# A change to a kernel

A Trainium2 kernel in raw Bass. Each change is traced through the code before it is run; then its result is given, and at the end why.

## The inputs

From the reference program:

~~~python
D_MODEL = 1024
BATCH = 1
SEQ = 512
DEPTH = 2
DEC_BATCH = 8
DEC_SEQ = 4
PAST_LEN = 4096
PAGE_SIZE = 128
HEAD_DIM = 64
GROUP_W = D_MODEL // 4
N_GH = GROUP_W // HEAD_DIM
D_MIX = 4 * GROUP_W
N_MEM = 256
XA_HEADS = 4
XA_HEAD_DIM = D_MODEL // XA_HEADS
D_FF = 4 * D_MODEL
CONV_W = 4
RGLRU_C = 8.0
RW_DECAY_RANK = D_MODEL // 16
RW_A_RANK = D_MODEL // 16
RW_GATE_RANK = D_MODEL // 8
RWKV_W = 3 * GROUP_W + RW_DECAY_RANK + RW_A_RANK + RW_GATE_RANK
MLSTM_W = 4 * GROUP_W + 2 * N_GH
RET_W = 4 * GROUP_W
RGLRU_W = 2 * GROUP_W
N_IN = MLSTM_W + RET_W + RGLRU_W + RWKV_W
CHUNK = 64
ROPE_BASE = 10000.0
ALPHA = (2.0 * DEPTH) ** 0.25
BETA = (8.0 * DEPTH) ** -0.25
LN_EPS = 1e-5
HEAD_EPS = 1e-6
RWKV_GN_EPS = 64e-5
kernel_name = 'hymba_mlstm_retnet_rglru_rwkv7_decoder_step'
F32 = jnp.float32
~~~

The reference program's inputs, by name, type and shape:

~~~text
x_prompt: float32 [1, 512, 1024]
x_sample: float32 [8, 4, 1024]
state_mlstm_C: float32 [2, 8, 4, 64, 64]
state_mlstm_n: float32 [2, 8, 4, 64]
state_mlstm_m: float32 [2, 8, 4]
state_ret: float32 [2, 8, 4, 64, 64]
state_rglru_h: float32 [2, 8, 256]
state_rglru_conv: float32 [2, 8, 3, 256]
state_rwkv_S: float32 [2, 8, 4, 64, 64]
state_rwkv_shift: float32 [2, 8, 1024]
cache_mem_k: float32 [2, 8, 256, 4, 256]
cache_mem_v: float32 [2, 8, 256, 4, 256]
mem_prompt: float32 [1, 256, 1024]
ln_in_g: float32 [1024]
ln_in_b: float32 [1024]
w_in: float32 [2, 1024, 3592]
mlstm_b_i: float32 [2, 4]
mlstm_b_f: float32 [2, 4]
mlstm_g: float32 [2, 256]
ret_g: float32 [2, 256]
conv_w: float32 [2, 4, 256]
conv_b: float32 [2, 256]
rg_w_a: float32 [2, 4, 64, 64]
rg_b_a: float32 [2, 256]
rg_w_x: float32 [2, 4, 64, 64]
rg_b_x: float32 [2, 256]
rg_lam: float32 [2, 256]
rwkv_mu: float32 [2, 1024]
rwkv_w0: float32 [2, 256]
rwkv_w2: float32 [2, 64, 256]
rwkv_a0: float32 [2, 256]
rwkv_a2: float32 [2, 64, 256]
rwkv_g2: float32 [2, 128, 256]
rwkv_k_k: float32 [2, 256]
rwkv_k_a: float32 [2, 256]
rwkv_r_k: float32 [2, 4, 64]
rwkv_lnx_g: float32 [2, 256]
rwkv_lnx_b: float32 [2, 256]
w_out: float32 [2, 1024, 1024]
ln1_g: float32 [2, 1024]
ln1_b: float32 [2, 1024]
xa_wq: float32 [2, 1024, 1024]
xa_wk: float32 [2, 1024, 1024]
xa_wv: float32 [2, 1024, 1024]
xa_wo: float32 [2, 1024, 1024]
ln2_g: float32 [2, 1024]
ln2_b: float32 [2, 1024]
w_up: float32 [2, 1024, 4096]
w_down: float32 [2, 4096, 1024]
ln3_g: float32 [2, 1024]
ln3_b: float32 [2, 1024]
~~~

## The kernel

This version passes the check below. Parts that the changes do not touch are left out, as marked.

~~~python
from contextlib import ExitStack
import concourse.bass as bass
from concourse import mybir
F32 = mybir.dt.float32
ALU = mybir.AluOpType
ACT = mybir.ActivationFunctionType
AX = mybir.AxisListType
P = 128
D = 1024
KC = D // P
DEPTH = 2
SEQ = 512
NB = 8
TS = 4
NS = NB * TS
# ... lines 16 to 21 left out
W512 = 512
# ... lines 23 to 38 left out
SLABS_IN = [(2056, 16), (2568, 20), (3080, 24), (0, 0), (512, 4), (1032, 8), (1544, 12)]
# ... lines 40 to 47 left out
def constants():
# ... lines 49 to 51 left out
    c["ident"] = np.eye(P)
# ... lines 53 to 76 left out
    ds = np.zeros((P, H, NS))
    ds[:NS] = np.where((seq_same & (js <= ts))[:, None, :],
                       np.exp(np.maximum(ts - js, 0)[:, None, :] * lg[None, :, None]), 0.0)
    c["decay_s"] = ds.reshape(P, H * NS)
# ... lines 81 to 96 left out
    sp = np.zeros((P, 2, P))
# ... lines 98 to 132 left out
    def up(self, ins, name, by=1):
        ins.then_inc(self[name], by)
        self.count[name] += by
        return self.count[name]
# ... lines 137 to 139 left out
class Banks:
    def __init__(self, sig, psum):
        self.sig, self.psum = sig, psum
# ... lines 143 to 146 left out
    def begin(self, pe, key, b):
        assert key not in self.turn, key
        if self.uses[b]:
            pe.wait_ge(self.sig[f"free{b}"], self.uses[b])
        self.uses[b] += 1
        self.turn[key] = (b, self.uses[b])
        return self.psum[:, b, :]
    def filled(self, ins, key):
        ins.then_inc(self.sig[f"full{self.turn[key][0]}"], 1)
    def take(self, eng, key):
        b, n = self.turn[key]
        eng.wait_ge(self.sig[f"full{b}"], n)
        return self.psum[:, b, :]
    def give(self, ins, key):
        ins.then_inc(self.sig[f"free{self.turn[key][0]}"], 1)
# ... lines 162 to 164 left out
def build(nc, A, O, table, where):
    with ExitStack() as ctx:
        def sb(name, cols):
            return ctx.enter_context(nc.sbuf_tensor(name, [P, cols], F32))
# ... lines 169 to 172 left out
        ring = sb("ring", 2 * KC * W512)
        tmp = sb("tmp", TMP)
        sm = sb("sm", 96)
        psum = ctx.enter_context(nc.psum_tensor("psum", [P, 8, 512], F32))
# ... lines 177 to 201 left out
        wring = cols(ring, 0, 2, KC, W512)
# ... lines 203 to 205 left out
        ident = const("ident")
# ... lines 207 to 219 left out
            v.wait_ge(sig["ln_rstd"], 5 * i + T + 1)
            sig.up(v.scalar_tensor_tensor(x, x, rstd[:n, T:T + 1], lnp[:n, 1, :], ALU.mult, ALU.add), "ln_done")
        def ln_scalar(s, sig, i, T):
            n = TILES[T][1]
            s.wait_ge(sig["ln_var"], 5 * i + T + 1)
            r = rstd[:n, T:T + 1]
            s.wait_ge(sig["s"], sig.up(s.activation(r, mv[:n, T, 1:2], ACT.Ln, bias=const("eps")[:n, 3:4]), "s"))
            sig.up(s.activation(r, r, ACT.Exp, scale=-0.5), "ln_rstd")
        def turn_x_tensor(pe, bk, sig, i, T, banks):
            t0, n = TILES[T]
            pe.wait_ge(sig["ln_done"], 5 * i + T + 1)
            for g in range(2):
                ps = bk.begin(pe, ("xT", i, T, g), banks[g]).rearrange("p (c t) -> p c t", c=4)
                for c in range(4):
                    ins = pe.transpose(ps[:, c, :n], xk[:n, T, (4 * g + c) * P:(4 * g + c + 1) * P], ident[:n, :n])
                bk.filled(ins, ("xT", i, T, g))
        def turn_x_scalar(s, bk, sig, i, T):
            t0, n = TILES[T]
            for g in range(2):
                ps = bk.take(s, ("xT", i, T, g)).rearrange("p (c t) -> p c t", c=4)
                bk.give(s.activation(xTv[:, 4 * g:4 * g + 4, t0:t0 + n], ps[:, :, :n], ACT.Copy), ("xT", i, T, g))
# ... lines 241 to 246 stand in the diff
            @block.tensor
            def _(pe):
                pe.wait_ge(s0["ident"], 16)
                for T in range(5):
                    turn_x_tensor(pe, b0, s0, 0, T, (2 * (T % 2), 2 * (T % 2) + 1))
            @block.scalar
            def _(s):
                s.wait_ge(s0["ident"], 16)
                for T in range(5):
                    ln_scalar(s, s0, 0, T)
                    if T:
                        turn_x_scalar(s, b0, s0, 0, T - 1)
                turn_x_scalar(s, b0, s0, 0, 4)
            @block.vector
            def _(v):
                for T in range(5):
                    v.wait_ge(s0[f"x{T}"], 16)
                    ln_vector(v, s0, 0, T)
            @block.sync
            def _(sp):
                xp = A["x_prompt"].rearrange("a (t p) d -> p (a t) d", p=P)
                n_first = where["eps"][0] + where["eps"][1]
                sp.dma_start(xk[:, 0, :], xp[:, 0, :]).then_inc(s0["x0"], 16)
                sp.dma_start(con[:, :n_first], table[:, :n_first]).then_inc(s0["ident"], 16)
                ln_params(sp, s0, A["ln_in_g"], A["ln_in_b"])
                for T in range(1, 4):
# ... lines 273 to 279 stand in the diff
        bk = Banks(sig, psum)
        with nc.Fori(0, DEPTH) as l:
            N_ROW_DMAS = len(ROWS) + 2
            N_SMALL_W = 11
            N_OUT1 = []
            def slab_read(sp, n):
                if n < 7:
                    bk.take(sp, ("z", SLABS_IN[n][1] + 3, 1))
                elif n < 9:
                    bk.take(sp, ("wout", 4, n - 7))
                elif n < 13:
                    bk.take(sp, ("kv", n - 9, 1))
                elif n < 15:
                    bk.take(sp, ("q", 4 * (n - 13) + 3, 1))
                elif n < 17:
                    bk.take(sp, ("wo", 4, n - 15))
                elif n < 25:
                    bk.take(sp, ("up", 4 * (n - 17) + 3, 1))
                elif n % 2 == 0:
                    bk.take(sp, ("down", (n - 25) // 2, 1, 1))
                else:
                    sp.wait_ge(sig["downread"], (n - 25) // 2 + 1)
            def out_slab(sp, n):
# ... lines 303 to 312 left out
                slab_read(sp, n - 2)
                if n >= 25:
                    q, r = (n - 25) // 2, (n - 25) % 2
                    sp.dma_start(cols(ring, (n % 2) * KC * W512, 2 * KC, W256),
                                 A["w_down"][bass.ds(l, 1), r * 2 * D:(r + 1) * 2 * D, q * W256:(q + 1) * W256]
                                 .rearrange("a (c p) n -> p (a c) n", p=P)).then_inc(sig[f"slab{n % 2}"], 16)
                    return
                sp.dma_start(wring[:, n % 2], A[name][bass.ds(l, 1), r * D:(r + 1) * D, c * W512:(c + 1) * W512]
                             .rearrange("a (c p) n -> p (a c) n", p=P)).then_inc(sig[f"slab{n % 2}"], 16)
# ... lines 322 to 332 left out
            oc2 = cols(tmp, region("tmp", 36), 36)
            orow1, orow2 = prow, prow2
# ... lines 335 to 391 left out
            n0x = cols(big, 28 * NT + 1024, 2, NB, HD)
            OM0 = [0, 6, 12, 18, 24]
            T28 = z(28, 2)
            T30 = z(30, 2)
            HALVES = ((0, slice(0, NT // 2)), (1, slice(NT // 2, NT)))
            def segs(v):
                if len(v.shape) == 2:
                    return v[:, SEQ:].rearrange("p (b t) -> p b t", b=NB)
                return v[:, :, SEQ:].rearrange("p n (b t) -> p n b t", b=NB)
            def prm(name, i):
                return pc[:, ROWS[name][0] + i:ROWS[name][0] + i + 1]
            conv0 = pc2[:, 0:48].rearrange("p (b i f) -> p f b i", b=NB, i=3)
            n0c = pc2[:, 48:64].rearrange("p (b q) -> p q b", b=NB)
            h0c = pc[:, row["state_rglru_h"]].rearrange("p (b f) -> p f b", b=NB)
            sh0 = pc[:, row["state_rwkv_shift"]].rearrange("p (b f) -> p f b", b=NB)
            ZPOS = {}
            for _, f0 in SLABS_IN:
                for f in range(f0, f0 + 4):
                    ZPOS[f] = len(ZPOS)
            def z_wait(eng, *fs):
                f = max(fs, key=ZPOS.get)
# ... lines 413 to 419 stand in the diff
            def product(pe, key, bank, rhs, lhsT_list):
                n = len(lhsT_list)
                m = lhsT_list[0].shape[1]
                for part, c in HALVES:
                    b, w = bank + 2 * part, c.stop - c.start
                    ps = bk.begin(pe, key + (part,), b)
                    for k in range(n):
                        ins = pe.matmul(ps[:m, :w], lhsT_list[k], rhs(k)[:, c], start=(k == 0), stop=(k == n - 1))
                    bk.filled(ins, key + (part,))
            def x_product(pe, key, bank, lhsT_list):
                product(pe, key, bank, lambda k: xTv[:, k, :], lhsT_list)
            def drain(eng, key, fn):
                for part, c in HALVES:
                    ps = bk.take(eng, key + (part,))
                    ins = fn(ps[:, :c.stop - c.start], c)
                    bk.give(ins, key + (part,))
                    bk.given(eng, key + (part,))
            SPARE = [(n, SLABS_IN[n][1] + i, half, k) for n in (4, 5, 6) for i in range(4) for half in range(2) for k in range(KC)]
            HALF_DONE = {}
            FILL_WA, FILL_GATES, FILL_BONUS, FILL_RWKV = 16, 16, 16, 0
            FILL_OM, FILL_X, FILL_ST, FILL_SA = 2, 2, 2, 1
            FILL_ROWS, FILL_A, FILL_A2 = 32, 4, 4
            def spare_products(pe, point, count, banks):
                at = HALF_DONE.get("at", 0)
                for n, f, half, k in SPARE[at:at + count]:
                    if k == 0 and half == 0 and f == SLABS_IN[n][1]:
                        slab_pe(pe, n)
# ... lines 447 to 449 left out
                    ps = psum[:, bk.turn[("z", f, half)][0], :c.stop - c.start]
                    i = f - SLABS_IN[n][1]
                    ins = pe.matmul(ps, wring[:, n % 2, k, i * P:(i + 1) * P], xTv[:, k, c], start=(k == 0), stop=(k == KC - 1))
# ... lines 453 to 459 left out
            with nc.Block() as block:
                @block.tensor
                def _(pe):
                    def gemm(n):
                        c0, f0 = SLABS_IN[n]
                        w = slab_pe(pe, n)
# ... lines 466 to 470 left out
                    bk.filled(pe.transpose(ps[:, :N_ROWS], prow[:N_ROWS, :], ident[:N_ROWS, :N_ROWS]), ("prow",))
                    ps = bk.begin(pe, ("prow2",), 5)
                    bk.filled(pe.transpose(ps[:, :64], prow2[:64, :], ident[:64, :64]), ("prow2",))
                    pe.wait_ge(sig["Sraw"], 16 * NB)
                    for pr in range(2):
                        ps = bk.begin(pe, ("SsT", pr), 6 + pr).rearrange("p (b c) -> p b c", b=4)
                        for b4 in range(4):
                            ins = pe.transpose(ps[:, b4, :], Sraw[:, b4, 2 * pr:2 * pr + 2, :].rearrange("p a b -> p (a b)"), ident)
# ... lines 479 to 507 left out
                    bk.filled(pe.transpose(ps[:126, :P], oc1[:, :], ident), ("orow1",))
                    for T in range(5):
                        t0, n = TILES[T]
                        pe.wait_ge(sig["dfeat"], 1)
                        for i, pair in enumerate(((X2, X4), (z(ZK_D, 2), z(ZV_D, 2)))):
                            ps = bk.begin(pe, ("dtok", T, i), 4 + i).rearrange("p (a c) -> p a c", a=4)
                            for j in range(2):
                                for pr in range(2):
                                    ins = pe.transpose(ps[:n, 2 * j + pr, :], pair[j][:, pr, t0:t0 + n], ident)
# ... lines 517 to 527 left out
                        for li, m in enumerate(levels):
# ... lines 529 to 535 left out
                            for h in range(H):
                                ins = pe.matmul(ps[:n, h, :n], om[:n, h, :n], (ident if m == 1 else Dm[:, h, :])[:n, :n],
# ... lines 538 to 561 left out
                        if T < 4:
# ... lines 563 to 576 left out
                            for cc in range(2):
                                c0 = cc * 64
# ... lines 579 to 585 left out
                                for pr in range(2):
                                    ins = pe.matmul(ps[c0:c0 + 64, pr, :], WKT[:, pr, c0:c0 + 64], ST[:, pr, :],
# ... lines 588 to 592 left out
                                for pr in range(2):
                                    pe.matmul(ps2[:, pr, :], ST[:, pr, :], z(ZR_D + pr)[:, t0 + c0:t0 + c0 + 64],
                                              start=True, stop=False, skip_group_check=True)
                                    for a in range(2):
                                        h = 2 * pr + a
                                        o = ps2[a * HD:a * HD + HD, pr, :]
                                        pe.matmul(o, Dtok[:, 3, pr, a * HD:a * HD + HD], KM[:, pr, a, 1, c0:c0 + 64],
                                                  start=False, stop=False, skip_group_check=True)
                                        ins2 = pe.matmul(o, SAn[:, h, :], BM[:, pr, a, 1, c0:c0 + 64],
# ... lines 602 to 604 left out
                                for pr in range(2):
                                    san = SAn[c0:c0 + 64, 2 * pr:2 * pr + 2, :].rearrange("p a b -> p (a b)")
                                    pe.matmul(ps[:, pr, :], Dtok[c0:c0 + 64, 1, pr, :], san, start=True, stop=False)
                                    ins = pe.matmul(ps[:, pr, :], Dtok[c0:c0 + 64, 2, pr, :], Dtok[c0:c0 + 64, 3, pr, :],
                                                    start=False, stop=True)
                                bk.filled(ins, ("st", cn))
                        else:
# ... lines 612 to 621 left out
                            for pr in range(2):
                                ins = pe.transpose(ps[:NS, pr, :], Xm[:, 0, pr * NS:pr * NS + NS], ident)
# ... lines 624 to 660 left out
                            for pr in range(2):
                                ps = bk.begin(pe, ("SsB", pr), 6 + pr).rearrange("p (b c) -> p b c", b=4)
                                for b4 in range(4):
                                    ins = pe.transpose(ps[:, b4, :], SsT[:, pr, 2 * b4:2 * b4 + 2, :].rearrange("p a b -> p (a b)"),
                                                       ident)
# ... lines 666 to 668 left out
                            for pr in range(2):
                                ins = pe.transpose(ps[:, pr, :], ST[:, pr, :], ident)
# ... lines 671 to 690 left out
                    def keys_values(pre, T, bank):
# ... lines 692 to 694 left out
                        for j, f in enumerate((zk, zk + 1, zv, zv + 1)):
                            ins = pe.transpose(ps[:n, j, :], z(f)[:, t0:t0 + n], ident)
                        bk.filled(ins, (pre + "tr", T))
                    def gate_tiles(T):
                        t0, n = TILES[T]
                        ps = bk.begin(pe, ("Agc", T), 5)[:, 0:36]
                        bk.filled(pe.transpose(ps[:n, :], rows[5][0:36, t0:t0 + n], ident[:36, :36]), ("Agc", T))
# ... lines 702 to 761 left out
                        else:
                            for pr in range(2):
                                ps = bk.begin(pe, (pre + "sts", pr), (1, 4)[pr] if pre == "A" else (3, 5)[pr])
                                for a in range(2):
                                    h = 2 * pr + a
                                    pe.wait_ge(sig[pre + "vx"], h + 1)
                                    ins = pe.matmul(ps[a * HD:a * HD + HD, :], k_[:NS, pr, a * HD:a * HD + HD],
                                                    x_[:NS, h % 2, :, :].rearrange("p a b -> p (a b)"), start=True, stop=True)
                                    if a == 0:
                                        sig.up(ins, pre + "vxread")
                                bk.filled(ins, (pre + "sts", pr))
                            if pre == "A":
                                ps = bk.begin(pe, ("Ans",), 6)[:, 0:16].rearrange("p (q b) -> p q b", q=2)
                                for pr in range(2):
                                    ins = pe.matmul(ps[:, pr, :], k_[:NS, pr, :], const("own")[:NS, :], start=True, stop=True)
                                bk.filled(ins, ("Ans",))
                    pe.wait_ge(sig["rot"], 1)
                    for T in range(5):
                        keys_values("A", T, 4)
                        gate_tiles(T)
                        key_scores("A", T, 7)
                        keys_values("B", T, 5)
# ... lines 784 to 796 stand in the diff
                        after(v, ins, "v")
                    tt, stt, ts = v.tensor_tensor, v.scalar_tensor_tensor, v.tensor_scalar
                    bk.take(v, ("prow",))
                    bk.give(v.tensor_copy(pc[:, :], psum[:, 4, :N_ROWS]), ("prow",))
                    bk.take(v, ("prow2",))
                    bk.give(v.tensor_copy(pc2[:, :], psum[:, 5, :64]), ("prow2",))
                    bk.given(v, ("prow",))
                    bk.given(v, ("prow2",))
                    v.memset(SAn[:, :, :], 0.0)
                    sig.up(v.memset(ST[:, :, :], 0.0), "zeroed")
                    lam = pc[:, row["rg_lam"]]
                    sig.up(stt(lamc[:, 0, :], lam, -1.0, lam, ALU.mult, ALU.max), "lam")
                    one(ts(lamc[:, 1, :], lam, -1.0, 0.0, ALU.mult, ALU.max))
                    v.wait_ge(sig["lamln"], 1)
                    one(tt(lamc[:, 1, :], lamc[:, 1, :], lamc[:, 0, :], ALU.add))
                    ts(lamc[:, 2, :], lamc[:, 1, :], -8.0, None, ALU.mult)
                    sig.up(ts(lamc[:, 1, :], lamc[:, 1, :], 8.0, None, ALU.mult), "lamc")
                    one(ts(omka[:, :], pc[:, row["rwkv_k_a"]], -1.0, 1.0, ALU.mult, ALU.add))
                    z_wait(v, 19)
                    v.tensor_copy(oc1[:, 72:78].rearrange("p (i f) -> p f i", i=3), z(ZX_C, 2)[:, :, SEQ - 3:SEQ])
                    for f in range(2):
                        v.tensor_copy(oc1[:, 78:126].rearrange("p (b i f) -> p f b i", b=NB, i=3)[:, f], segs(z(ZX_C + f))[:, :, 1:4])
# ... lines 819 to 856 left out
                    v.tensor_copy(oc2[:, 0:2], X2[:, :, SEQ - 1])
                    v.tensor_copy(oc2[:, 2:18].rearrange("p (b f) -> p f b", b=NB), segs(X2)[:, :, :, 3])
# ... lines 859 to 910 left out
                    bk.give(v.tensor_copy(orow1[:126, :], psum[:126, 6, :P]), ("orow1",))
                    for T in range(5):
# ... lines 913 to 921 left out
                        idb = ident[:n, :n].unsqueeze(1).broadcast_to([n, H, n])
# ... lines 923 to 938 left out
                        if T < 4:
                            bk.given(v, ("UV", T))
                            for cc in range(2):
                                c0, cn = 64 * cc, 2 * T + cc
                                ps = bk.take(v, ("SA", cn))
                                bk.give(stt(SAn[c0:c0 + 64].rearrange("p a b -> p (a b)"), ps[c0:c0 + 64, 0:256], -1.0,
                                            UV[c0:c0 + 64].rearrange("p a b -> p (a b)"), ALU.mult, ALU.subtract), ("SA", cn))
# ... lines 946 to 1082 left out
                    def prompt_state(pre, T):
# ... lines 1084 to 1096 left out
                        if pre == "A":
                            for pr in range(2):
                                ins = ts(nb_[:, pr, :], const("sum64"), ncol[:, pr:pr + 1], None, ALU.mult)
                            if T == 3:
                                v.tensor_copy(oc2[:, 18:20], ncol)
# ... lines 1102 to 1105 left out
                    def decode_states(pre):
# ... lines 1107 to 1125 left out
                                ins = stt(Rs[:, pr], Rs[:, pr], const("g_chunk_s")[:, pr:pr + 1], ps, ALU.mult, ALU.add)
                            bk.give(ins, (pre + "sts", pr))
                        if pre == "A":
                            ns = oc2[:, 20:36].rearrange("p (b q) -> p q b", b=NB)
                            one(tt(ns, n0c, carry[:, :, 4:12], ALU.mult))
                            ps = bk.take(v, ("Ans",))[:, 0:16].rearrange("p (q b) -> p q b", q=2)
                            bk.give(tt(ns, ns, ps, ALU.add), ("Ans",))
                            bk.given(v, ("Ans",))
                            sig.up(v.memset(sm[:, 84:85], 0.0), "oc2")
                        bk.given(v, (pre + "nd", T))
                        sig.up(v.memset(sm[:, 85:86], 0.0), pre + "h")
                    for T in range(5):
                        keys_values("A", T)
                        exponents(T)
                        keys_values("B", T)
                        weights("B", T)
                        weights("A", T)
                        if T < 4:
                            prompt_state("B", T)
                            normalise(T)
                            prompt_state("A", T)
                        else:
# ... lines 1148 to 1153 stand in the diff
                        v.wait_ge(sig[pre + "rs"], 1)
                        one(tt(z(q0, 2), z(q0, 2), sq, ALU.mult))
# ... lines 1156 to 1163 stand in the diff
                    def lam_decay():
                        s.wait_ge(sig["lam"], 1)
                        after(s, act(lamc[:, 0, :], lamc[:, 0, :], ACT.Exp, scale=-1.0), "s")
                        sig.up(act(lamc[:, 0, :], lamc[:, 0, :], ACT.Ln, bias=1.0), "lamln")
                    def z_tiles(n):
                        f0 = SLABS_IN[n][1]
                        for f in range(f0, f0 + 4):
                            for half, c in HALVES:
                                z_half(f, half, c)
                    def z_half(f, half, c):
                        fn = ACT.Sigmoid if f in (6, 7) else ACT.Silu if f in (14, 15) else ACT.Copy
                        scale = QSCALE if f in (2, 3, 10, 11) else 1.0
                        ps = bk.take(s, ("z", f, half))
                        bk.give(act(z(f)[:, c], ps[:, 0:c.stop - c.start], fn, scale=scale), ("z", f, half))
                    def spare_tiles(point):
                        while spare_read[0] < HALF_DONE[point]:
                            n, f, half, _ = SPARE[KC * spare_read[0]]
                            z_half(f, half, HALVES[half][1])
                            spare_read[0] += 1
                    spare_read = [0]
                    def both(key, dst, fn, **kw_):
                        drain(s, key, lambda ps, c: act(dst[:, c], ps, fn, **kw_))
# ... lines 1186 to 1358 left out
                    done(g.memset(qpad_b, 0.0))
                    for T in range(5):
                        t0, n = TILES[T]
                        for pre, q0, pad in (("A", ZQ_A, qpad), ("B", ZQ_B, qpad_b)):
                            if pre == "B" and T == 0:
                                g.wait_ge(sig["rot"], 1)
                            if T:
                                bk.given(g, (pre + "sc", T - 1))
                            for a in range(2):
                                r = slice(a * HD, a * HD + HD)
                                done(g.tensor_copy(pad[r, :, a, :n], z(q0, 2)[r, :, t0:t0 + n]), pre + "pad")
                        if T < 4:
                            if T:
                                bk.given(g, ("Bnd", T - 1))
                            done(g.tensor_tensor(qx, z(ZQ_B, 2)[:, :, t0:t0 + n], const("xi", 2, P), ALU.mult), "Bqx")
                        else:
                            g.wait_ge(sig["Azero"], 1)
                            for a in range(2):
                                r = slice(a * HD, a * HD + HD)
                                done(g.tensor_tensor(qspad_b[r, :, a, :], z(ZQ_B, 2)[r, :, SEQ:], const("xi_s", 2, NS)[r], ALU.mult), "Bqs")
                @block.sync
                def _(sp):
# ... lines 1381 to 1394 stand in the diff
                        a = lay(name)
                        if name == "state_rwkv_shift" or name == "state_rglru_h":
                            a = a.rearrange("a b (f p) -> (a b f) p", p=P)
                        elif name == "conv_w":
                            a = a.rearrange("a i (f p) -> (a i f) p", p=P)
                        elif name == "rwkv_r_k":
                            a = a.rearrange("a (f h) d -> (a f) (h d)", h=2)
                        else:
                            a = a.rearrange("a (f p) -> (a f) p", p=P)
                        sp.dma_start(prow[r0:r0 + k, :], a).then_inc(sig["rows"], 16)
                    sp.dma_start(prow2[0:48, :], lay("state_rglru_conv").rearrange("a b i (f p) -> (a b i f) p", p=P)).then_inc(sig["rows"], 16)
                    sp.dma_start(prow2[48:64, :], lay("state_mlstm_n").rearrange("a b (q h) d -> (a b q) (h d)", h=2)).then_inc(sig["rows"], 16)
                    sp.wait_ge(sig["y"], 32)
                    for b in range(NB):
                        src = A["state_rwkv_S"][bass.ds(l, 1), b].rearrange("a h v k -> v (a h) k")
                        sp.dma_start(Sraw[(b % 2) * HD:(b % 2) * HD + HD, b // 2], src).then_inc(sig["Sraw"], 16)
                    sp.wait_ge(sig["wzero"], 1)
                    w = sig["small_w"]
                    gsrc = A["w_in"][bass.ds(l, 1), :, GATE_COL:GATE_COL + 8].rearrange("a (c p) n -> p (a c) n", p=P)
                    sp.dma_start(wgate[:, :, 0:4], gsrc[:, :, 0:4]).then_inc(w, 16)
                    sp.dma_start(wgate[:, :, 32:36], gsrc[:, :, 4:8]).then_inc(w, 16)
                    for i, name in enumerate(("rg_w_a", "rg_w_x")):
                        for a in range(2):
                            r = slice(a * HD, a * HD + HD)
                            src = A[name][bass.ds(l, 1)].rearrange("z (q a) i j -> a i (z q) j", a=2)[a]
                            sp.dma_start(wax[r, i, :, r], src).then_inc(w, 16)
                    for i, name in enumerate(("rwkv_w2", "rwkv_a2")):
                        sp.dma_start(wwa[i * 64:i * 64 + 64, 2 * i:2 * i + 2, :].rearrange("p f c -> p (f c)"),
                                     A[name][bass.ds(l, 1)].rearrange("a k n -> (a k) n")).then_inc(w, 16)
                    sp.dma_start(wg2.rearrange("p f c -> p (f c)"), A["rwkv_g2"][bass.ds(l, 1)].rearrange("a k n -> (a k) n")).then_inc(w, 16)
                    sp.dma_start(bif[0:4, 0:1], A["mlstm_b_i"][bass.ds(l, 1)].rearrange("a h -> h a"), allow_slow_non_contiguous=True).then_inc(w, 16)
                    sp.dma_start(bif[32:36, 1:2], A["mlstm_b_f"][bass.ds(l, 1)].rearrange("a h -> h a"), allow_slow_non_contiguous=True).then_inc(w, 16)
                    sp.dma_start(m0[0:4, :], A["state_mlstm_m"][bass.ds(l, 1)].rearrange("a b h -> h (a b)"),
                                 allow_slow_non_contiguous=True).then_inc(sig["m0"], 16)
                    for n in range(2, 7):
                        in_slab(n)
                    def put(name, src, view, waits):
                        waits()
                        sp.dma_start(view(O[name][bass.ds(l, 1)]), src, allow_slow_non_contiguous=name in ("p_m", "s_m")).then_inc(sig["out1"], 16)
# ... lines 1434 to 1441 left out
                    for b in range(NB):
                        sp.dma_start(O["s_S"][bass.ds(l, 1), b].rearrange("a h v k -> v (a h) k"),
                                     Sraw[(b % 2) * HD:(b % 2) * HD + HD, b // 2]).then_inc(sig["Sout"], 16)
                    for a in range(2):
                        sp.dma_start(O["p_S"][bass.ds(l, 1), 0].rearrange("z (q a) v k -> a v (z q) k", a=2)[a],
# ... lines 1447 to 1449 left out
                    for name, dst, sem in (("state_mlstm_C", Cs, "As"), ("state_ret", Rs, "Bs")):
                        for pr in range(2):
                            src = A[name][bass.ds(l, 1), :, 2 * pr:2 * pr + 2].rearrange("a b h k v -> (h k) (a b) v")
                            sp.dma_start(dst[:, pr], src).then_inc(sig[sem], 16)
# ... lines 1454 to 1467 left out
                    bk.given(sp, ("orow2",))
                    put("p_h", orow2[0:2, :], lambda o: o.rearrange("a b (f p) -> (a b f) p", p=P), lambda: None)
                    put("s_h", orow2[2:18, :], lambda o: o.rearrange("a b (f p) -> (a b f) p", p=P), lambda: None)
                    put("p_n", orow2[18:20, :], lambda o: o.rearrange("a b (q h) d -> (a b q) (h d)", h=2), lambda: None)
                    put("s_n", orow2[20:36, :], lambda o: o.rearrange("a b (q h) d -> (a b q) (h d)", h=2), lambda: None)
# ... lines 1473 to 1491 left out
            pvs = cols(tmp, 10260, 2, W512)
            Y = [z(f) for f in (6, 7, 14, 15, 18, 19, 20, 21)]
            def project_tensor(pe, pre, left, slabs, i):
                w = [slab_pe(pe, n) for n in slabs]
# ... lines 1496 to 1504 left out
            def residual(v, key, T, half):
                n = TILES[T][1]
                x = xk[:n, T, half * W512:half * W512 + W512]
# ... lines 1508 to 1510 left out
            with nc.Block() as block:
                @block.tensor
                def _(pe):
                    project_tensor(pe, "wout", Y, (7, 8), 0)
                    pe.wait_ge(sig["mem"], 16)
                    for nt in range(2):
                        for g in range(2):
                            ps = bk.begin(pe, ("memT", nt, g), 6 + g).rearrange("p (c t) -> p c t", c=4)
                            for c in range(4):
                                k = 4 * g + c
                                ins = pe.transpose(ps[:, c, :], mems[:, nt, k * P:(k + 1) * P], ident)
# ... lines 1522 to 1525 left out
                    for s_ in range(4):
                        w = slab_pe(pe, 9 + s_)
# ... lines 1528 to 1534 left out
                        if s_ == 2:
                            for nt in range(2):
                                bk.given(pe, ("kv", 1, nt))
                            for nt in range(2):
                                for g in range(2):
                                    ps = bk.begin(pe, ("KpT", nt, g), 4 + g).rearrange("p (c t) -> p c t", c=4)
                                    for c in range(4):
                                        k = 4 * g + c
                                        ins = pe.transpose(ps[:, c, :], kpt[:, nt, k * P:(k + 1) * P], ident)
# ... lines 1544 to 1546 left out
                    for n in (13, 14):
                        w = slab_pe(pe, n)
# ... lines 1549 to 1567 left out
                    for T in range(4):
# ... lines 1569 to 1572 left out
                        for hp in range(2):
                            ps = bk.begin(pe, ("pT", T, hp), 6 + hp).rearrange("p (a n t) -> p a n t", a=2, n=2)
                            for a in range(2):
                                for nt in range(2):
                                    ins = pe.transpose(ps[:, a, nt, :], Pm[:, 2 * hp + a, nt * P:(nt + 1) * P], ident)
# ... lines 1578 to 1587 left out
                    def turn_keys(b):
                        pe.wait_ge(sig[f"K{b % 2}"], 16 * (b // 2 + 1))
                        for nt in range(2):
                            for g in range(2):
                                key = ("KbT", b, nt, g)
                                ps = bk.begin(pe, key, 4 + 2 * nt + g).rearrange("p (c t) -> p c t", c=4)
                                for c in range(4):
                                    k = 4 * g + c
                                    ins = pe.transpose(ps[:, c, :], Kr[:, b % 2, nt, k * P:(k + 1) * P], ident)
# ... lines 1597 to 1616 left out
                    for nt in range(2):
                        ins = pe.transpose(ps[:, nt * P:(nt + 1) * P], sTs[:, nt, :], ident)
# ... lines 1619 to 1621 left out
                    for nt in range(2):
                        ins = pe.transpose(ps[:, nt * P:(nt + 1) * P], Ps[:, nt * P:(nt + 1) * P], ident)
# ... lines 1624 to 1626 left out
                    for b in range(NB):
                        pe.wait_ge(sig[f"V{b % 2}"], 16 * (b // 2 + 1))
                        pe.wait_ge(sig["pOwn"], b + 1)
                        for half in range(2):
                            for nt in range(2):
                                ins = pe.matmul(psum[:, 5 + half, :], pOwn[:, b, nt, :], Vr[:, b % 2, nt, half * W512:half * W512 + W512],
# ... lines 1633 to 1639 left out
                    for half in range(2):
                        bk.given(pe, ("pvs", half))
                        ps = bk.begin(pe, ("pvT", half), 5 + half).rearrange("p (c t) -> p c t", c=4)
                        for c in range(4):
                            ins = pe.transpose(ps[:, c, :], pvs[:, half, c * P:(c + 1) * P], ident)
# ... lines 1645 to 1665 left out
                        sig.up(v.tensor_tensor(Pm, Pm, inv.unsqueeze(2).broadcast_to([P, H, NMEM]), ALU.mult), "P")
# ... lines 1667 to 1681 left out
                    sig.up(v.tensor_scalar(Ps, Ps, inv[:, 0:1], None, ALU.mult), "P")
# ... lines 1683 to 1697 left out
                def _(s):
# ... lines 1699 to 1707 left out
                    for s_ in range(4):
                        dst = kpt if s_ < 2 else Vp
                        for nt in range(2):
                            ps = bk.take(s, ("kv", s_, nt))
                            bk.give(act(dst[:, nt, (s_ % 2) * W512:(s_ % 2) * W512 + W512], ps, ACT.Copy), ("kv", s_, nt))
# ... lines 1713 to 1774 left out
                def _(sp):
# ... lines 1776 to 1778 left out
                    ln_params(sp, sig, A["ln1_g"][bass.ds(l, 1)].rearrange("a n -> (a n)"), A["ln1_b"][bass.ds(l, 1)].rearrange("a n -> (a n)"))
# ... lines 1780 to 1782 left out
                    def kv_load(name, dst, b, s_):
                        sp.dma_start(dst[:, b % 2], A[name][bass.ds(l, 1), b].rearrange("a (t p) h d -> p (a t) (h d)", p=P)).then_inc(sig[f"{s_}{b % 2}"], 16)
# ... lines 1785 to 1794 left out
                    ln_params(sp, sig, A["ln2_g"][bass.ds(l, 1)].rearrange("a n -> (a n)"), A["ln2_b"][bass.ds(l, 1)].rearrange("a n -> (a n)"))
                    for nt in range(2):
                        bk.given(sp, ("kv", 1, nt))
                    sp.dma_start(O["p_mem_k"][bass.ds(l, 1)].rearrange("a b (t p) h d -> p (a b t) (h d)", p=P), kpt).then_inc(sig["memout"], 16)
# ... lines 1799 to 1802 left out
                    sp.dma_start(O["p_mem_v"][bass.ds(l, 1)].rearrange("a b (t p) h d -> p (a b t) (h d)", p=P), Vp).then_inc(sig["memout"], 16)
# ... lines 1804 to 1818 left out
            with nc.Block() as block:
                @block.tensor
                def _(pe):
                    def turn_down(q, pair):
                        done = HALVES[0 if pair == 0 else 1][0]
                        for i in range(2):
                            for half in range(done + 1):
                                bk.given(pe, ("down", q, i, half))
                        ps = bk.begin(pe, ("dt", q, pair), 4 * (q % 2) + (0, 2, 1)[pair]).rearrange("p (a c) -> p a c", a=2)
                        for T in range(2 * pair, min(2 * pair + 2, 5)):
                            t0, n = TILES[T]
                            for i in range(2):
                                ins = pe.transpose(ps[:n, T % 2, i * P:(i + 1) * P], yT[q % 2][:, i, t0:t0 + n], ident)
                        bk.filled(ins, ("dt", q, pair))
                    for g in range(2):
                        bk.given(pe, ("xT", 1, 4, g))
                    for n in range(8):
                        w = slab_pe(pe, 17 + n)
                        for i in range(4):
                            f = 4 * n + i
                            x_product(pe, ("up", f), f % 2, [w[:, k, i * P:(i + 1) * P] for k in range(KC)])
                    for q in range(4):
                        w = [None, None]
                        halves = [(0, 1)] if q < 3 else [(0,), (1,)]
# ... lines 1843 to 1849 stand in the diff
                                for half in hs:
                                    key, c = ("down", q, i, half), HALVES[half][1]
                                    if r == 0:
                                        bk.begin(pe, key, 4 * (q % 2) + 2 * i + half)
                                    ps = psum[:, bk.turn[key][0], :c.stop - c.start]
                                    for k in range(2 * KC):
                                        ins = pe.matmul(ps, w[r][:, k, i * P:(i + 1) * P], hT[:, 2 * KC * r + k, c],
                                                        start=(r == 0 and k == 0), stop=(r == 1 and k == 2 * KC - 1))
                                    if r == 1:
                                        bk.filled(ins, key)
                                if q < 3 and (i, r) == (1, 0):
                                    sig.up(ins, "downread")
                                    if q:
                                        for pair in range(3):
                                            turn_down(q - 1, pair)
                                if q == 3 and hs == (0,) and (i, r) == (0, 0):
                                    for pair in range(3):
                                        turn_down(2, pair)
                                if q == 3 and hs == (1,) and (i, r) == (0, 1):
                                    turn_down(3, 0)
                    for T in range(2):
                        turn_x_tensor(pe, bk, sig, 2, T, (2, 3))
                    for pair in (1, 2):
                        turn_down(3, pair)
                    for T in (2, 3, 4):
                        turn_x_tensor(pe, bk, sig, 2, T, (2, 3))
                @block.vector
                def _(v):
                    for q in range(4):
                        for T in range(5):
                            n = TILES[T][1]
                            x = xk[:n, T, q * W256:(q + 1) * W256]
                            ps = bk.take(v, ("dt", q, T // 2))
                            ins = v.scalar_tensor_tensor(x, x, ALPHA, ps[:n, (T % 2) * W256:(T % 2) * W256 + W256], ALU.mult, ALU.add)
                            if T % 2 or T == 4:
                                bk.give(ins, ("dt", q, T // 2))
                            if q == 3:
                                if T % 2 or T == 4:
                                    bk.given(v, ("dt", q, T // 2))
                                else:
# ... lines 1890 to 1905 left out
                        bk.give(s.activation(yT[q % 2][:, i, c], ps[:, :c.stop - c.start], ACT.Copy), ("down", q, i, half))
                    for q in range(3):
                        for i in range(2):
                            for half in range(2):
                                down_half(q, i, half)
                    down_half(3, 0, 0)
                    down_half(3, 1, 0)
                    down_half(3, 0, 1)
                    ln_scalar(s, sig, 2, 0)
                    ln_scalar(s, sig, 2, 1)
                    down_half(3, 1, 1)
                    turn_x_scalar(s, bk, sig, 2, 0)
                    turn_x_scalar(s, bk, sig, 2, 1)
                    ln_scalar(s, sig, 2, 2)
                    ln_scalar(s, sig, 2, 3)
                    turn_x_scalar(s, bk, sig, 2, 2)
                    ln_scalar(s, sig, 2, 4)
                    turn_x_scalar(s, bk, sig, 2, 3)
                    turn_x_scalar(s, bk, sig, 2, 4)
                @block.sync
                def _(sp):
# ... lines 1927 to 1932 stand in the diff
            def _(sp):
                sp.dma_start(yp, xk[:, 0:4, :]).then_inc(s0["out"], 16)
                sp.dma_start(ys, xk[:NS, 4, :]).then_inc(s0["out"], 16)
                sp.wait_ge(s0["out"], 32)
_OUTS = [("y_prompt", (1, SEQ, D)), ("y_sample", (NB, TS, D)),
         ("p_C", (DEPTH, 1, H, HD, HD)), ("p_n", (DEPTH, 1, H, HD)), ("p_m", (DEPTH, 1, H)),
         ("p_R", (DEPTH, 1, H, HD, HD)), ("p_h", (DEPTH, 1, 256)), ("p_conv", (DEPTH, 1, 3, 256)),
         ("p_S", (DEPTH, 1, H, HD, HD)), ("p_shift", (DEPTH, 1, D)),
         ("p_mem_k", (DEPTH, 1, NMEM, H, 256)), ("p_mem_v", (DEPTH, 1, NMEM, H, 256)),
         ("s_C", (DEPTH, NB, H, HD, HD)), ("s_n", (DEPTH, NB, H, HD)), ("s_m", (DEPTH, NB, H)),
         ("s_R", (DEPTH, NB, H, HD, HD)), ("s_h", (DEPTH, NB, 256)), ("s_conv", (DEPTH, NB, 3, 256)),
         ("s_S", (DEPTH, NB, H, HD, HD)), ("s_shift", (DEPTH, NB, D))]
def kernel(**inputs):
    import numpy as np
    import concourse.bacc as bacc
    from concourse.bass_utils import run_bass_kernel_spmd
    nc = bacc.Bacc("TRN2", target_bir_lowering=False, num_devices=1)
    arrays, ins, outs = {}, {}, {}
    for name, a in inputs.items():
        a = np.ascontiguousarray(a)
        arrays["in_" + name] = a
        ins[name] = nc.dram_tensor("in_" + name, a.shape, F32, kind="ExternalInput").ap()
# ... lines 1955 to 1962 left out
~~~

## The check

Each version is built for the chip and then run in the instruction-level simulator with its race detector on. The run must end, and the outputs must be finite and agree with the reference within bounds. A version can fail by a data race, a semaphore race, a deadlock, NaN or inf, wrong values, a read of memory that it has not written, or a refusal by the build. The simulator fills memory that was never written with NaN and refuses most reads of bytes that still belong to an earlier tile.

## Change 1, to the kernel above

~~~diff
--- before.py
+++ after.py
@@ -241,6 +241,10 @@
         def ln_params(sp, sig, g, b):
             sig.up(sp.dma_start(lnp[:, 0, :], g.partition_broadcast(P)), "ln_param", 16)
             sig.up(sp.dma_start(lnp[:, 1, :], b.partition_broadcast(P)), "ln_param", 16)
+        def first_slab(sp, n, layer, sem):
+            c0 = SLABS_IN[n][0]
+            sp.dma_start(wring[:, n], A["w_in"][bass.ds(layer, 1), :, c0:c0 + W512]
+                         .rearrange("a (c p) n -> p (a c) n", p=P)).then_inc(sem, 16)
         s0 = Signals(nc, ctx, "in_")
         b0 = Banks(s0, psum)
         with nc.Block() as block:
@@ -273,7 +277,10 @@
                     sp.dma_start(xk[:, T, :], xp[:, T, :]).then_inc(s0[f"x{T}"], 16)
                 sp.dma_start(xk[:NS, 4, :], A["x_sample"].rearrange("b t d -> (b t) d")).then_inc(s0["x4"], 16)
                 sp.dma_start(con[:, n_first:], table[:, n_first:]).then_inc(s0["con"], 16)
+                for n in range(2):
+                    first_slab(sp, n, 0, s0["w"])
                 sp.wait_ge(s0["con"], 16)
+                sp.wait_ge(s0["w"], 32)
         engines = list(nc.engines.keys())
         nc.multi_engine_barrier(engines, sems_to_clear=s0.numbers())
         sig = Signals(nc, ctx, "")
@@ -413,7 +420,8 @@
                 bk.given(eng, ("z", f, 0))
                 bk.given(eng, ("z", f, 1))
             def slab_pe(pe, n):
-                pe.wait_ge(sig[f"slab{n % 2}"], 16 * (n // 2 + 1))
+                if n >= 2:
+                    pe.wait_ge(sig[f"slab{n % 2}"], 16 * (n // 2))
                 return wring[:, n % 2, :, :]
             def after(eng, ins, name):
                 eng.wait_ge(sig[name], sig.up(ins, name))
@@ -784,13 +792,13 @@
                         key_scores("B", T, 6)
                         outputs("B", T, 2)
                         outputs("A", T, 0)
+                    pe.wait_ge(sig["oc2"], 1)
+                    ps = bk.begin(pe, ("orow2",), 3)
+                    bk.filled(pe.transpose(ps[:36, :P], oc2[:, :], ident), ("orow2",))
                     head_means("A", z(ZQ_A, 2), 0)
                     head_means("B", z(ZQ_B, 2), 4)
                     head_variances("A", X2, 0)
                     head_variances("B", X4, 4)
-                    pe.wait_ge(sig["oc2"], 1)
-                    ps = bk.begin(pe, ("orow2",), 6)
-                    bk.filled(pe.transpose(ps[:36, :P], oc2[:, :], ident), ("orow2",))
                 @block.vector
                 def _(v):
                     def one(ins):
@@ -1148,6 +1156,8 @@
                             decode_states("B")
                             normalise(T)
                             decode_states("A")
+                    ps = bk.take(v, ("orow2",))
+                    bk.give(v.tensor_copy(orow2[:36, :], ps[:36, :P]), ("orow2",))
                     center("A", z(ZQ_A, 2))
                     center("B", z(ZQ_B, 2))
                     for pre, q0, g0, sq, gain in (("A", ZQ_A, ZO_A, X2, "mlstm_g"), ("B", ZQ_B, ZG_B, X4, "ret_g")):
@@ -1156,8 +1166,6 @@
                         for i in range(2):
                             ins = stt(z(g0 + i), z(q0 + i), prm(gain, i), z(g0 + i), ALU.mult, ALU.mult)
                         sig.up(ins, "y" + pre)
-                    bk.take(v, ("orow2",))
-                    bk.give(v.tensor_copy(orow2[:36, :], psum[:36, 6, :P]), ("orow2",))
                 @block.scalar
                 def _(s):
                     act = s.activation
@@ -1381,14 +1389,11 @@
                     def lay(name):
                         return A[name][bass.ds(l, 1)]
                     def slab(n, src):
-                        if n >= 2:
-                            slab_read(sp, n - 2)
+                        slab_read(sp, n - 2)
                         sp.dma_start(wring[:, n % 2], src).then_inc(sig[f"slab{n % 2}"], 16)
                     def in_slab(n):
                         c0 = SLABS_IN[n][0]
                         slab(n, A["w_in"][bass.ds(l, 1), :, c0:c0 + W512].rearrange("a (c p) n -> p (a c) n", p=P))
-                    in_slab(0)
-                    in_slab(1)
                     sp.dma_start(yp, xk[:, 0:4, :]).then_inc(sig["y"], 16)
                     sp.dma_start(ys, xk[:NS, 4, :]).then_inc(sig["y"], 16)
                     for name, (r0, k) in ROWS.items():
@@ -1843,7 +1848,7 @@
                         for hs in halves:
                             for i, r in ([(0, 0), (1, 0), (0, 1), (1, 1)] if q < 3 else [(0, 0), (0, 1), (1, 0), (1, 1)]):
                                 if w[r] is None:
-                                    pe.wait_ge(sig[f"slab{(25 + 2 * q + r) % 2}"], 16 * ((25 + 2 * q + r) // 2 + 1))
+                                    slab_pe(pe, 25 + 2 * q + r)
                                     w[r] = cols(ring, ((25 + 2 * q + r) % 2) * KC * W512, 2 * KC, W256)
                                     if q == 0:
                                         pe.wait_ge(sig["h"], 2 * KC * (r + 1))
@@ -1927,6 +1932,11 @@
                     ln_params(sp, sig, A["ln3_g"][bass.ds(l, 1)].rearrange("a n -> (a n)"), A["ln3_b"][bass.ds(l, 1)].rearrange("a n -> (a n)"))
                     for n in range(19, 33):
                         out_slab(sp, n)
+                    slab_read(sp, 31)
+                    first_slab(sp, 1, 1 - l, sig["next"])
+                    slab_read(sp, 32)
+                    first_slab(sp, 0, 1 - l, sig["next"])
+                    sp.wait_ge(sig["next"], 32)
             nc.multi_engine_barrier(engines, sems_to_clear=sig.numbers())
         with nc.Block() as block:
             @block.sync
~~~

### Trace

1. The hunks in order.
- Hunk 1 adds `first_slab(sp, n, layer, sem)`: an SP DMA of `w_in` columns c0..c0+512 of one layer into `wring[:, n]`, completion increment 16.
- Hunk 2 issues slabs 0 and 1 of layer 0 in the opening block on `s0["w"]` and waits for 32.
- Hunk 3 makes `slab_pe` wait only for n >= 2, at `16 * (n // 2)`.
- Hunks 4 to 6 move the "orow2" transpose and its copy ahead of the head means; the bank goes from 6 to 3.
- Hunk 7 drops `in_slab(0)`, `in_slab(1)` and the `if n >= 2` guard.
- Hunk 8 replaces a direct wait for the down slabs by `slab_pe`.
- Hunk 9 adds, at the end of SP's last block, `slab_read(sp, 31)`, `first_slab(1)`, `slab_read(sp, 32)`, `first_slab(0)` and a wait on `sig["next"]` for 32.

2. Hunks 1 and 2. SLABS_IN[0] gives c0 = 2056 and SLABS_IN[1] gives 2568. `wring` is `cols(ring, 0, 2, KC, W512)`, so `wring[:, n]` is [128, 8, 512], the same destination form that the old `in_slab` wrote with `n % 2`. In the opening block the printed lines touch `xk`, `con`, `lnp`, `mv`, `rstd`, `xTv` and PSUM, and not `ring`. Two DMAs share `s0["w"]`, but the only wait is for 32, the full sum of both, so intermediate counts are never consumed. The wait precedes the barrier that clears `s0.numbers()`. Whether "w" is created on first use is in the left-out Signals lines; other names are used the same way in print. Layer 0's data is in place before the loop.

3. Hunk 3, counts. The semaphores "slab0" and "slab1" are now raised first by n = 2 and n = 3. For n = 2 the wait is 16·1, met by one DMA; n = 3 likewise on slab1. A middle trip: n = 17 on slab1 follows 3,5,7,9,11,13,15,17, eight DMAs, 128 = 16·8. The last: n = 32 on slab0, the DMAs 2..32 even are sixteen, 256 = 16·16. Counts agree. Can two DMAs of one parity be in flight at once, so that a count is met early? Slab n+2 is issued only after `slab_read(sp, n)`, which follows PE's use of slab n, which followed its full count. They never overlap.

4. Hunk 8. For q = 0, r = 0, n = 25: `slab_pe` waits slab1 for 16·12; odd DMAs 3..25 are twelve. The return value is discarded, and `w[r]` is then set from `cols(ring, ...)`. Closed by that arithmetic.

5. Hunk 7. `in_slab(n)` is now called for n = 2..6 only, so `slab_read` gets 0..4, the branch `n < 7`, key ("z", f0+3, 1). The guard removed was true for all of these. Nothing else printed calls `slab` with n < 2.

6. Hunks 4 to 6. PE waits `sig["oc2"] >= 1`, then begins bank 3. That signal is raised in `decode_states("A")`, which needs "Ans" and "Asts", both issued by PE earlier, inside `outputs("A", 4, 0)` in the same loop. So the wait does not precede its own producer. Could bank 3 be held by something freed only later on Vector? ("Bsts", 0) is in bank 3 and is given in `decode_states("B")`, which runs before `decode_states("A")`. Vector's take of "orow2" comes before `center`, and PE fills it before `head_means`, so the two orders match. The copy reads `ps[:36, :P]` of the taken bank, consistent with `ps[:36, :P]` written. Whether another left-out user of bank 3 is pending cannot be seen; `begin` would wait for its free count. SP's `bk.given(sp, ("orow2",))` still guards the puts.

7. Hunk 9, the destinations. Slab 31 is odd, so it occupies ring half 1; slab 32 occupies half 0. `first_slab(sp, 1, ...)` writes half 1 after `slab_read(sp, 31)`, and `first_slab(sp, 0, ...)` writes half 0 after `slab_read(sp, 32)`. The pairing is right. The layer is `1 - l`: 1 for l = 0, and 0 for l = 1, in range both times; the last load is unused. `sig["next"]` is waited at 32, the full sum, before the clear.

8. Hunk 9, the waits. What does `slab_read(sp, 32)` resolve to? 32 is even and >= 25, so it takes ("down", 3, 1, 1), which PE fills at q = 3, i = 1, r = 1, half 1. Satisfiable.
What does `slab_read(sp, 31)` resolve to? 31 is odd: `sp.wait_ge(sig["downread"], (n - 25) // 2 + 1)` gives 6 // 2 + 1 = 4. Earlier callers reach `out_slab(sp, 32)` at most, that is `slab_read(30)`; the largest odd argument had been 29, from n = 31, asking for 3.

9. Who raises "downread"? The printed PE line is `if q < 3 and (i, r) == (1, 0): sig.up(ins, "downread")`. For q = 0, 1, 2, `halves` is `[(0, 1)]`, so (1, 0) occurs once per q. The counts are 1, 2, 3. For q = 3 the halves are (0,) and (1,), (1, 0) is reached twice, and `q < 3` is false both times. The default `by=1` applies. The count therefore ends at 3 in each layer.

10. Could a residue help? The barrier at the loop's end clears `sig.numbers()`, so no layer starts above 0; in layer 0 there is no prior layer at all. The diff changes nothing on the "downread" increment. Vector and Scalar lines 1890 to 1905 are left out, but the semaphore marks PE's read of the ring half, and the printed Scalar and Vector lines do not raise it.

11. Consequence. In layer 0, SP issues slab 32's DMA, then stops at `downread >= 4`. PE, Vector and Scalar finish their block without needing SP again, but nothing raises the semaphore to 4. SP never reaches `first_slab` or the barrier, and the others wait there for it.

12. Weighing. The stop at step 11 is met in the first layer on every schedule. The ring halves, slab counts and bank move close, and no earlier race appears in the printed lines. The forecast is a hang at SP's `slab_read(sp, 31)`: it wants 4 and the count stays at 3. A refusal of `1 - l` as an index expression is a small remaining chance.

Verdict before the run: it deadlocks (chance of passing: 3 in 100).

### Result

The version deadlocked.

~~~text
DeadlockException: Deadlock detected!
simulate(): machine quiescent with 5 timeline(s) still parked — deadlock:
  Core 0: PE waits for PL, PL waits for SP, SP waits for PE.
  The program has branches, so an instruction said to be still to come may never run.
  Core 0: PE is stuck at I-7648 (EventSemaphore, just after kernel.py:234): barrier_Pool_Activation_PE_DVE_SP_release (Sem97) is 0 and must be >= 1. PL I-4016 (EventSemaphore, just before kernel.py:1777) adds 4 on each pass of its loop, and PL is stuck in that loop at I-7654; 4 more instructions would add to it.
  Core 0: PL is stuck at I-7654 (EventSemaphore): barrier_Pool_Activation_PE_DVE_SP_gather (Sem96) is 3 and must be >= 4. SP I-4012 (Drain, just before kernel.py:1781) adds 1 on each pass of its loop, and SP is stuck in that loop at I-7624; 19 more instructions would add to it.
  Core 0: SP is stuck at I-7624 (RegisterMove, just before kernel.py:246): downread (Sem245) is 3 and must be >= 4. PE I-6517 (Matmult, kernel.py:1861) adds 1 on each pass of its loop, and PE is stuck in that loop at I-7648; 2 more instructions would add to it.
  Core 0: ACT is stuck at I-7646 (EventSemaphore, just after kernel.py:240): barrier_Pool_Activation_PE_DVE_SP_release (Sem97) is 0 and must be >= 1. PL I-4016 (EventSemaphore, just before kernel.py:1777) adds 4 on each pass of its loop, and PL is stuck in that loop at I-7654; 4 more instructions would add to it.
  ... the rest is left out
~~~

## Trying a fix

Steps 8 and 9 found it: SP's line in the message has downread at 3 against 4, since PE raises it only for `q < 3`. A repair can supply the fourth count after PE's last read of slab 31: q = 3, `hs == (1,)`, `(i, r) == (1, 0)`.

~~~diff
--- before.py
+++ after.py
@@ -1863,6 +1863,7 @@
                                     if r == 1:
                                         bk.filled(ins, key)
+                                if (i, r) == (1, 0) and 1 in hs:
+                                    sig.up(ins, "downread")
                                 if q < 3 and (i, r) == (1, 0):
-                                    sig.up(ins, "downread")
                                     if q:
                                         for pair in range(3):
~~~

For q below 3, `hs` is (0, 1), so each still raises "downread" once; q = 3 adds one, at the last matmul that reads ring half 1. The total is 4, and SP's earlier waits keep their meaning. That matmul has r = 0 and gets no `bk.filled`, so its increment stands alone. What remains is a fault hidden behind the stop, in the load for layer `1 - l`, the clearing of the semaphores or layer 1; each looks sound in print. Chance of passing: 90 in 100.

The patched version passed the check.

The run confirms that the count of 4 is reached in both layers, the loop ends and the outputs agree; the patched version was not run on a chip. The patch cures the fault and gives up nothing of the change. Waiting only for `slab_read(sp, 32)` before both loads should also serve, since PE fills that product after its last read of slab 31, but it would tie the load of slab 1 to a later product; it was not run. No hunk was tested alone.

## Why change 1 failed

The deciding rule comes from the code: a wait must not ask for more increments than its semaphore receives between two clears, and here, with the barrier clearing `sig.numbers()` on each pass, that is what one pass of the loop body produces. Before the change the largest odd argument of `slab_read` was 29, which asks for 3. The Trainium skill's TensorE page states that MATMULs complete in program order, so the added increment marks the end of the reads.

On a chip, not run, the wait would stay unmet too; the skill's hang page lists unsatisfiable semaphore waits as a cause of hangs.

The trace in hindsight. Step 9 decided it, with step 8 supplying the demand that the count is held against.

The slab counts recompute: odd slabs 3 to 17 are eight, odd slabs 3 to 25 are twelve, even slabs 2 to 32 are sixteen.

Step 6 placed the "Ans" and "Asts" products inside `outputs("A", 4, 0)`, whose header is left out, and left other users of bank 3 unseen. Step 2 took the creation of "w" on trust, and step 10 rested partly on left-out Vector and Scalar lines. The patched version keeps the bank move and the `1 - l` index and passes, which settles the doubts about bank 3, "w" and the build; the deadlock message settles that the count had no other source.

To carry over. When a change calls an existing wait helper with an index beyond its former range, compute the value that the helper then demands and count the producer's increments, including any guard such as `q < 3` that was sized for the old range.
